# A change to a kernel

A Trainium2 kernel in raw Bass. Each change is traced through the code before it is run; then its result is given, and at the end why.

## The inputs

From the reference program:

~~~python
D_MODEL = 1024
BATCH = 1
SEQ = 1024
DEPTH = 1
CHUNK = 64
Q_BLOCK = 128
SGU_CHUNK = 128
HEAD_DIM = 64
D_ATTN = D_MODEL // 2
N_ATTN_HEADS = D_ATTN // HEAD_DIM
D_SGU = D_MODEL // 2
SGU_GROUP_DIM = 64
N_SGU_GROUPS = D_SGU // SGU_GROUP_DIM
D_MIX = D_ATTN + D_SGU
D_IN = 3 * D_ATTN + N_ATTN_HEADS + 2 * D_SGU
D_FF = -(-8 * D_MODEL // (3 * 256)) * 256
EPS = 1e-6
CTX_LEN = 256
GRID_W = 64
N_HEADS = 16
N_KV_HEADS = 4
GROUP = N_HEADS // N_KV_HEADS
HEAD_DIM_2 = D_MODEL // N_HEADS
ATTN_WIDTH = N_HEADS * HEAD_DIM_2
KV_WIDTH = N_KV_HEADS * HEAD_DIM_2
WINDOW = 128
ROPE_BASE = 10000.0
CONV_WIDTH = D_MODEL
CONV_SIZE = 3
N_EXPERTS = 16
EXPERT_FF = D_MODEL
CAPACITY_FACTOR = 2
N_MOD = 6
IN_WIDTH = ATTN_WIDTH + 2 * KV_WIDTH + 3 * CONV_WIDTH + 2 * D_MODEL
NEG_INF = -1e30
_drawn_inputs = setup_inputs
def setup_inputs(seed=0):
    out = dict(first_inputs(seed))
    for name, value in second_inputs(seed + 1).items():
        if name != "x":
            out[name + "_2"] = value
    return out
def setup_inputs(seed=0):
    import zlib
    import numpy as np
    out = dict(_drawn_inputs(seed))
    spreads = {}
    factors = {'sgu_ln_g': 4.874,
     'sgu_ln_b': 8.0,
     'ctx_2': 20.699,
     'b_mod_2': 3.038,
     'norm1_g_2': 7.39,
     'attn_sink_2': 8.0,
     'norm2_g_2': 51.621,
     'final_norm_g_2': 7.518,
     'c_ctx_2': 5.181,
     'w_proj_attn_2': 3.121}
    for name, (base, spread) in spreads.items():
        noise = np.random.default_rng([zlib.crc32(name.encode()), seed]).standard_normal(out[name].shape)
        drawn = base * np.exp(spread * noise) if base else spread * noise
        out[name] = jnp.asarray(drawn.astype(out[name].dtype))
    for name, factor in factors.items():
        out[name] = (out[name] * factor).astype(out[name].dtype)
    return out
~~~

## The kernel

This version passes the check below. Parts that the changes do not touch are left out, as marked.

~~~python
from contextlib import ExitStack
import numpy as np
import concourse.bass as bass
from concourse import mybir
F32 = mybir.dt.float32
F32R = mybir.dt.float32r
U32 = mybir.dt.uint32
ALU = mybir.AluOpType
ACT = mybir.ActivationFunctionType
AX = mybir.AxisListType
KB = 256
EPS = 1e-6
NEG = -1.0e30
NT = 8
SLAB = 204.25
# ... lines 16 to 22 stand in the diff
    "pool_once": "xt2 gu_sum h_out hx2_last st_sum zmul tn_diff_p y_low_p",
    "rows_dma": "rows_in xrows_in", "grow_dma": "sqrow_a crows_in", "sqrow_dma": "sqrow_b", "x1_dma": "x1_back cx_in",
    "mod_st00": "mod_st00 x2s0", "mod_st01": "mod_st01 x2s1", "mod_st10": "mod_st10 x2s2", "mod_st11": "mod_st11 x2s3",
    "g_st0": "x1s4 x2s4 g_st0", "g_st1": "x1s5 x2s5 g_st1", "g_st2": "x1s6 x2s6 g_st2", "g_st3": "x1s7 x2s7 g_st3",
    "scaled_a": "at_scaled_a zu_scaled_a",
    "scaled_v": "x_scaled at_scaled_v zu_scaled_v xt1_scaled xt1_diff_v",
    "scaled_p": "at_scaled_p xt1_diff_p",
    "high": "x_high at_high zu_high xn2_high h_high md_high tn_high o2_high y_high m2_high xe_high hb_high",
    "low": "x_low at_low zu_low xn2_low h_low o2_low y_low m2_low hb_low xe_low md_low tn_low",
# ... lines 32 to 36 left out
    "pe_route": "a2_turned lg_acc lc_acc x3_turned aff_turned", "act_route": "lg_exp act_table x3T_out_a x3_scaled",
# ... lines 38 to 49 left out
class Marks:
    def __init__(self, new_sem):
        self.new_sem, self.sems, self.count, self.value = new_sem, {}, {}, {}
    def sem(self, name):
        name = SEM_OF.get(name, name)
# ... lines 55 to 57 left out
    def counted(self, name):
        return self.count.get(SEM_OF.get(name, name), 0)
# ... lines 60 to 62 left out
    def then_inc(self, sem, by):
        return self
class Engine:
# ... lines 66 to 68 left out
    def did(self, name, *key):
        return self._counted(name, key, 1)
# ... lines 71 to 74 left out
    def _counted(self, name, key, by):
        m = self.marks
        m.count[SEM_OF.get(name, name)] = m.counted(name) + by
        m.value[(name, *key)] = m.value[(name,)] = m.counted(name)
        return m.sem(name), by
    def wait_ge(self, name, *key):
        m = self.marks
        if self.e is None:
            return
        value = m.value[(name, *key)] if key or name[-1] != "~" else m.counted(name)
        sem = m.sem(name)
        if self.seen.get(sem.name, 0) < value:
            self.e.wait_ge(sem, value)
            self.seen[sem.name] = value
# ... lines 89 to 99 left out
    def matmul(self, o, l, r, first, last, **k):
        return Unsent() if self.e is None else self.e.matmul(o, l, r, start=first, stop=last, **k)
    def transpose(self, o, i, ident):
        return Unsent() if self.e is None else self.e.transpose(o, i, ident)
    def activation(self, o, i, fn, **k):
        return Unsent() if self.e is None else self.e.activation(o, i, fn, **k)
    def tensor_tensor(self, o, a, b, op):
        return Unsent() if self.e is None else self.e.tensor_tensor(o, a, b, op)
    def tensor_scalar(self, o, a, s1, s2, op0, *op1):
        return Unsent() if self.e is None else self.e.tensor_scalar(o, a, s1, s2, op0, *op1)
    def scalar_tensor_tensor(self, o, a, s, b, op0, op1):
        return Unsent() if self.e is None else self.e.scalar_tensor_tensor(out=o, in0=a, scalar=s, in1=b, op0=op0, op1=op1)
    def tensor_tensor_reduce(self, **k):
        return Unsent() if self.e is None else self.e.tensor_tensor_reduce(**k)
    def tensor_tensor_scan(self, *a):
        return Unsent() if self.e is None else self.e.tensor_tensor_scan(*a)
    def tensor_copy(self, o, i):
        return Unsent() if self.e is None else self.e.tensor_copy(o, i)
    def tensor_reduce(self, *a):
        return Unsent() if self.e is None else self.e.tensor_reduce(*a)
    def reciprocal(self, o, i):
        return Unsent() if self.e is None else self.e.reciprocal(o, i)
    def memset(self, o, v):
        return Unsent() if self.e is None else self.e.memset(o, v)
    def affine_select(self, **k):
        return Unsent() if self.e is None else self.e.affine_select(**k)
    def bn_stats(self, o, i):
        return Unsent() if self.e is None else self.e.bn_stats(o, i)
    def bn_aggr(self, o, i):
        return Unsent() if self.e is None else self.e.bn_aggr(o, i)
    def stream_shuffle(self, o, i, order):
        return Unsent() if self.e is None else self.e.stream_shuffle(o, i, order)
    def max(self, o, i):
        return Unsent() if self.e is None else self.e.max(o, i)
# ... lines 134 to 140 left out
        return Unsent() if self.e is None else self.e.dma_start(o, i, accum_op=ALU.add)
# ... lines 142 to 151 left out
def wrows(w, c0, n, k0=0, nk=8):
# ... lines 153 to 155 left out
def half512(h):
    return slice(h * 512, (h + 1) * 512)
# ... lines 158 to 163 left out
):
    ctx = ExitStack()
    with ctx:
# ... lines 167 to 182 left out
        def piece(kb, n, dt):
            at_ = (int(kb * KB), n, dt)
            if at_ not in pieces:
                assert at_[0] + n <= SLAB * KB, (kb, n)
                pieces[at_] = nc.alloc_sbuf_tensor_at(f"m{len(pieces)}", [128, n], dt, offset=base + 4 * at_[0])
            return pieces[at_][:]
# ... lines 189 to 192 left out
        PS = ctx.enter_context(nc.psum_tensor("PS", [128, 8, 512], F32))
# ... lines 194 to 200 left out
        def ar(kb, *dims):
            return shaped(piece(AR0 + kb, int(np.prod(dims)), F32), dims)
        def rr(kb, *dims):
            return shaped(piece(AR0 + kb, int(np.prod(dims)), F32R), dims)
        sil = [ar(152, 512), ar(154, 512)]
# ... lines 206 to 209 left out
        WT = []
# ... lines 211 to 214 left out
        def rows4(w, c0, k0, nk=4, gain=None):
            WT.append(([(whole, wrows(w, c0, 512, k0, nk))], nk, 512, None if gain is None else gain + k0))
        def pair(wa, ca, cb_, gain=None):
# ... lines 218 to 289 left out
        def w_high(act, n):
            if n >= W_END:
                return
            _, nk, cols_, gain = WT[n]
# ... lines 294 to 297 left out
            elif n >= 2:
                act.wait_ge(*w_done.get(n - 2, ("w_low", 0)))
            if gain is None:
                act.activation(H, v, ACT.Copy).then_inc(*act.did("w_high", n))
                return
            act.wait_ge("setup_vec")
            for k in range(nk):
                act.activation(H[:, k, :], v[:, k, :], ACT.Copy, scale=vcol(gain, k, 1)).then_inc(*act.did("w_high", n, k))
            act.named("w_high", n)
        def w_low(dve, n):
            if n >= W_END:
                return
            _, nk, cols_, gain = WT[n]
# ... lines 311 to 337 left out
        def tok_group(pe, n, i, k0, nk, K, lhs, sem, key, freed_by, wk0=0):
# ... lines 339 to 346 left out
        def ps(sem, *key):
            return PS[:, bank_of.get((sem, *key), 0), :]
        def turn4(pe, src, k0, m, sem, key, freed_by):
            b = pe.bank(*freed_by)
            bank_of[(sem, *key)] = b
            for k in range(m):
                t = pe.transpose(PS[:, b, tile128(k)], src[:, tile128(k0 + k)], ident)
            t.then_inc(*pe.did(sem, *key))
        def turned(sem, *key, m=4):
            return ps(sem, *key)[:, 0:m * 128].rearrange("p (k n) -> p k n", n=128)
        ssq, ssum, rs8 = sm(8, 2), sm(8), sm(8)
        one, bfc = sm(1), sm(1)
        def square(act, src, acc, sem, *key, junk=None):
            act.wait_ge("act_junk~")
            act.activation(sil[0] if junk is None else junk, src, ACT.Square, accum_out=acc).then_inc(*act.did("act_junk~", sem, *key))
        def mean_of(dve, ss, n, tag, *key):
            dve.wait_ge("dve_order~")
            dve.tensor_scalar(ss, ss, 1.0 / n, EPS, ALU.mult, ALU.add).then_inc(*dve.did("mean", tag, *key))
        def root_of(act, ss, tag, *key):
            act.wait_ge("mean", tag, *key)
            act.activation(ss, ss, ACT.Sqrt).then_inc(*act.did("root", tag, *key))
        def inverse_of(dve, ss, rs, tag, *key):
            dve.wait_ge("root", tag, *key)
            dve.reciprocal(rs, ss).then_inc(*dve.did("rstd", tag, *key))
        def sums4(dve, h0, two, ss=None, sq=None):
            ss, sq = ssum if ss is None else ss, ssq if sq is None else sq
            s4 = slice(h0, h0 + 4)
            if two:
                dve.tensor_tensor(ss[:, s4], sq[:, s4, 0], sq[:, s4, 1], ALU.add).then_inc(*dve.did("dve_order~"))
            else:
                dve.tensor_copy(ss[:, s4], sq[:, s4, 0]).then_inc(*dve.did("dve_order~"))
# ... lines 378 to 392 left out
        def setup_sp(sp):
            for i in range(NT):
                sp.dma_start(X[:, i, :], x[0, tile128(i), :]).then_inc(*sp.landed(f"x_in{i}", "x"))
# ... lines 396 to 398 left out
        def setup_pool(pool):
            pool.memset(ident, 0.0).then_inc(*pool.did("pool_order~"))
            pool.wait_ge("pool_order~")
            pool.affine_select(out=ident, in_=ident, compare_op=ALU.not_equal, fill=1.0, base=0,
                               pattern=[[-1, 128]], channel_multiplier=1).then_inc(*pool.did("masks", "ident"))
            pool.memset(negm, 0.0).then_inc(*pool.did("pool_order~"))
            pool.wait_ge("pool_order~")
            pool.affine_select(out=negm, in_=negm, compare_op=ALU.is_ge, fill=NEG, base=0,
                               pattern=[[-1, 128]], channel_multiplier=1).then_inc(*pool.did("masks", "negm"))
            pool.memset(one, 1.0).then_inc(*pool.did("masks", "one"))
        def setup_act(act):
            rows = [(mix_norm_g[0], 8), (out_norm_g[0], 8), (ffn_norm_g[0], 8), (c_2[0], 8), (c_ctx_2, 8)]
# ... lines 411 to 417 left out
            act.wait_ge("masks", "one")
            act.activation(tab, one, ACT.Sqrt).then_inc(*act.did("act_table"))
# ... lines 420 to 437 left out
        def x_square(act, i):
            act.wait_ge(f"x_in{i}", "x")
            square(act, X[:, i, :], ssum[:, i:i + 1], "x", i, junk=x_junk)
        def x_highs(act, i):
            for k0 in (0, 4):
                act.wait_ge("x_turned", i, k0)
                act.activation(xh[:, k0:k0 + 4, tile128(i)], turned("x_turned", i, k0), ACT.Copy).then_inc(*act.did("x_high", i, k0))
# ... lines 445 to 449 left out
        def x_scale(dve, j):
            dve.wait_ge("act_junk~", "x", 2 * j + 1)
            mean_of(dve, ssum[:, 2 * j:2 * j + 2], 1024, "x", j)
            inverse_of(dve, ssum[:, 2 * j:2 * j + 2], rs8[:, 2 * j:2 * j + 2], "x", j)
            dve.wait_ge("rstd", "x", j)
            for i in (2 * j, 2 * j + 1):
                dve.tensor_scalar(X[:, i, :], X[:, i, :], rs8[:, i:i + 1], None, ALU.mult).then_inc(*dve.did("x_scaled", i))
        def setup_dve(dve):
            dve.wait_ge("x_in0", "x")
            dve.tensor_tensor_reduce(out=x_junk_v, in0=X[:, 0, :], in1=X[:, 0, :], scale=1.0, scalar=0.0,
                                     op0=ALU.mult, op1=ALU.add, accum_out=ssum[:, 0:1]).then_inc(*dve.did("dve_order~"))
# ... lines 461 to 482 left out
        def setup_pe(pe):
            pe.wait_ge("masks", "ident")
# ... lines 485 to 510 left out
        def q1_evacuate(e, g):
# ... lines 512 to 516 left out
            if e.name == "ACT":
                e.activation(q1_place(g), ps("q1_acc", g), ACT.Copy).then_inc(*e.did("q1_out_a", g))
# ... lines 519 to 554 left out
        def in_act(act):
            w_high(act, W_V)
            act.wait_ge("gate", "min")
            act.activation(fa[0:8], fa[0:8], ACT.Exp).then_inc(*act.did("act_in", "gate_exp"))
            act.wait_ge("act_in", "gate_exp")
            act.activation(fa[0:8], fa[0:8], ACT.Ln, bias=1.0).then_inc(*act.did("act_in", "gate_ln"))
# ... lines 561 to 563 left out
            for i in range(0, NT, 2):
                act.wait_ge("v1_acc", 1, i)
                act.activation(v1[:, i, :], PS[:, i, :], ACT.Copy).then_inc(*act.did("v1_out_a", i))
        def in_dve(dve):
# ... lines 568 to 571 left out
            dve.tensor_scalar(fa[0:8], fz[0:8], -1.0, None, ALU.mult).then_inc(*dve.did("gate", "neg"))
            dve.wait_ge("gate", "neg")
            dve.tensor_tensor(fa[0:8], fa[0:8], fz[0:8], ALU.min).then_inc(*dve.did("gate", "min"))
            w_low(dve, W_V)
            dve.wait_ge("act_in", "gate_ln")
            dve.scalar_tensor_tensor(ctmp[0:8], fz[0:8], 0.0, fa[0:8], ALU.min, ALU.subtract).then_inc(*dve.did("gate", "log"))
            dve.wait_ge("gate", "log")
            dve.wait_ge("masks", "one")
            dve.tensor_tensor_scan(cTk[0:8], one[0:8].to_broadcast([8, 1024]), ctmp[0:8], 0.0, ALU.mult, ALU.add).then_inc(
                *dve.did("gate_c"))
            dve.wait_ge("gate_c")
            dve.tensor_scalar(c8[0:8], cTk[0:8], -8.0, None, ALU.mult).then_inc(*dve.did("gate", "c8"))
# ... lines 584 to 589 left out
        def in_pool(pool):
            pool.wait_ge("gate", "c8")
# ... lines 592 to 702 left out
        def p1_evacuate(e, s, c):
# ... lines 704 to 710 left out
            if e.name == "ACT":
                e.activation(o, p, ACT.Copy).then_inc(*e.did("p1_out_a", s, c))
# ... lines 713 to 722 left out
        def o1_take(act, g):
# ... lines 724 to 726 left out
            act.activation(ot1, PS[:, 7, :], ACT.Copy).then_inc(*act.did("o1_taken", g))
# ... lines 728 to 784 left out
        def attn1_pool(pool):
            for s in range(NS1):
# ... lines 787 to 790 left out
                else:
                    pool.wait_ge(f"cb_in{p % 2}", p)
                    pool.wait_ge("masks", "negm")
# ... lines 794 to 804 left out
        def at_scale(e, i):
            if at_scaler(i) != e.name:
                return
            e.wait_ge("rstd", "at", 0)
            e.wait_ge("rstd", "at", 1)
            if e.name == "ACT":
                e.activation(at8[:, i, :], at8[:, i, :], ACT.Copy, scale=rsa[:, i:i + 1]).then_inc(*e.did("at_scaled_a", i))
# ... lines 812 to 822 left out
        def z_part(pe, s, i, kg):
# ... lines 824 to 830 left out
            t.then_inc(*pe.did("z_acc", s, i, kg))
# ... lines 832 to 860 left out
        def z_act(act):
# ... lines 862 to 874 left out
            for i in range(NT):
                act.wait_ge("at_turned", i)
                act.activation(ma[0][:, :, tile128(i)], turned("at_turned", i), ACT.Copy).then_inc(*act.did("at_high", i))
# ... lines 878 to 882 left out
            for i in range(NT):
                act.wait_ge("z_acc", 1, i, 1)
                act.activation(zu[:, i, :], ps("z_acc", 1, i), ACT.Gelu).then_inc(*act.did("z_out", 1, i))
                if i == 3:
                    act.wait_ge("ws_turned", 0)
                    act.activation(wsT[:, 0:4, :], turned("ws_turned", 0), ACT.Copy).then_inc(*act.did("ws_out_a", 0))
# ... lines 889 to 895 left out
        def z_dve(dve):
            w_low(dve, W_Z + 2)
            o1_scale(dve, 7)
            for h in (1, 0):
                dve.wait_ge("act_junk~", "at", 4 * h + 3)
# ... lines 901 to 913 left out
            dve.tensor_scalar(zr, mvv[:, :, 1], 1.0, EPS, ALU.mult, ALU.add).then_inc(*dve.did("mean", "ln"))
# ... lines 915 to 917 left out
            dve.wait_ge("rstd", "ln")
# ... lines 919 to 928 left out
            dve.tensor_copy(wsT[:, 4:8, :], turned("ws_turned", 4)).then_inc(*dve.did("ws_out_v", 4))
# ... lines 930 to 947 left out
        def merge_pe(pe):
            pe.wait_ge("ws_out_a", 0)
# ... lines 950 to 956 left out
            def wo_group(c, kg, i):
                pe.wait_ge(*(("zu_low", i) if kg else ("at_low", i)))
# ... lines 959 to 985 left out
        def merge_act(act):
# ... lines 987 to 992 left out
            for i in range(0, NT, 2):
                act.wait_ge("rstd", "zu", i // 4)
                act.activation(zu[:, i, :], zu[:, i, :], ACT.Copy, scale=rs8[:, i:i + 1]).then_inc(*act.did("zu_scaled_a", i))
            for i in range(NT):
                act.wait_ge("zu_turned", i)
                act.activation(mz[0][:, :, tile128(i)], turned("zu_turned", i), ACT.Copy).then_inc(*act.did("zu_high", i))
# ... lines 999 to 1726 left out
            dve.scalar_tensor_tensor(q2s[:, s4], q2s[:, s4], 1.0 / 1024, q2e[:, s4], ALU.mult, ALU.add).then_inc(*dve.did("mean", "h2", h))
# ... lines 1728 to 2151 left out
        def st_c11(act, c):
# ... lines 2153 to 2156 left out
            else:
                act.activation(st_dst(c, "11"), ps("st_acc", c, "P2"), ACT.Copy).then_inc(*act.did("st_c11", c))
# ... lines 2159 to 2248 left out
        def residual_norm(dve, i):
            dve.wait_ge("rstd", "x2", 1)
# ... lines 2251 to 2323 left out
        def second_act(act):
# ... lines 2325 to 2328 left out
            act.activation(kc[:, 0, :], ps("kc_acc", 0)[:, 0:256], ACT.Copy).then_inc(*act.did("kc_out_a"))
# ... lines 2330 to 2393 left out
            act.activation(tab, one, ACT.Exp).then_inc(*act.did("act_table"))
# ... lines 2395 to 2552 left out
        def y_high(act, h, k):
# ... lines 2554 to 2562 left out
            act.activation(yh_of(h, k), yl_raw[h][:, k, :], ACT.Copy).then_inc(*act.did("y_high", h, k))
# ... lines 2564 to 2626 left out
        def values2(pe, g):
# ... lines 2628 to 2633 left out
            for n, j in enumerate(ks):
                for a in range(2):
                    vs = slice((2 * pr + a) * 64, (2 * pr + a + 1) * 64)
                    val = vc[:, int(j[1]), vs] if isinstance(j, str) else v2[:, j, vs]
                    rows = PT2[a][:, n, :] if n < 4 else PT5[:, a, :]
# ... lines 2639 to 2661 left out
        def mix_pe(pe):
# ... lines 2663 to 2665 left out
            pe.wait_ge("kc_out_a")
# ... lines 2667 to 2689 left out
        def p2_evacuate(e, s, c):
# ... lines 2691 to 2698 left out
            if e.name == "ACT":
                e.activation(p2_place(s, c), p, ACT.Copy).then_inc(*e.did("p2_out_a", s, c))
            else:
                e.tensor_copy(p2_place(s, c), p).then_inc(*e.did("p2_out_v", s, c))
        def exp2(act, s, a):
# ... lines 2704 to 2709 left out
            act.activation(v, v, ACT.Exp, bias=nms[:, i % 2, h:h + 1], scale=-1.0, accum_out=rsum[:, i % 2, h:h + 1]).then_inc(
                *act.did("s2_exp", s, a))
        def sink_exp(act, g):
            hs = slice(8 * (g % 2), 8 * (g % 2) + 8)
            act.wait_ge("sink_arg", g)
            act.activation(esk[:, hs], esk[:, hs], ACT.Exp).then_inc(*act.did("sink_exp", g))
        def o2_take(act, g):
# ... lines 2717 to 2719 left out
            act.activation(on[g % 2], PS[:, 7, :], ACT.Copy).then_inc(*act.did("o2_taken", g))
# ... lines 2721 to 2742 left out
        def max2(dve, s):
            i, pr, j, heads = step2(s)
            n = 128 * len(keys2(i))
            for a in range(2):
# ... lines 2747 to 2750 left out
                dve.tensor_tensor_reduce(out=S2[s % 3][a][:, 0:n], in0=scores(2 * a)[:, 0:n], in1=(amask if i else amask0)[:, 0:n],
                                         scale=-0.125, scalar=nsink[:, h:h + 1], op0=ALU.add, op1=ALU.min,
                                         accum_out=nms[:, i % 2, h:h + 1]).then_inc(*dve.did("s2_max", s, a))
        def row_sums2(dve, g):
# ... lines 2755 to 2757 left out
            dve.wait_ge("sink_exp", g)
            dve.tensor_tensor(rinv[:, hs], esk[:, hs], rsum[:, i % 2, hs], ALU.add).then_inc(*dve.did("dve_order~"))
            dve.wait_ge("dve_order~")
# ... lines 2761 to 2772 left out
        def mix_dve(dve):
            dve.wait_ge("amask")
            dve.wait_ge("sink_in")
            dve.tensor_scalar(nsink, sinkr, -1.0, None, ALU.mult).then_inc(*dve.did("dve_order~"))
            dve.wait_ge("dve_order~")
# ... lines 2778 to 2862 left out
        def proj_act(act):
            act.wait_ge("pc_acc", 15)
            for h in range(2):
                if h:
                    w_high(act, W_PA + 1)
                for k in range(8):
                    act.wait_ge("o2_out", 8 * h + 6 + k // 4)
                    act.activation(by_tile(oh[:, k, half512(h)]), o2_raw(k, h), ACT.Copy).then_inc(*act.did("o2_high", h, k))
            for n in range(16):
# ... lines 2872 to 2877 left out
                act.activation(m2h[:, n // 2, half512(n % 2)], M_[:, n // 2, half512(n % 2)], ACT.Copy).then_inc(
# ... lines 2879 to 2930 left out
        gated, junk = sil
# ... lines 2932 to 2934 left out
        tab = sm(1)
# ... lines 2936 to 2956 left out
        def x2_tile_load(sp, i):
# ... lines 2958 to 2965 left out
            sp.dma_start(x3b[i % 4], x2_dram[tile128(i), :]).then_inc(*sp.landed(f"x_in{i % 4}", "x2", i))
# ... lines 2967 to 3025 left out
        def out2_act(act):
# ... lines 3027 to 3029 left out
            for what, *part in ROUTE:
                i, *part = part or (0,)
                if what == "out" and part[2] == 8:
                    c = part[0]
                    act.wait_ge("x3_half~", i, c)
                    square(act, x3b[i % 4][:, half512(c)], q3[:, i, c:c + 1], "x3", i, c, junk=junk)
                elif what == "norm":
                    act.wait_ge("mean", "x3", i)
                    act.activation(s3[:, i:i + 1], s3[:, i:i + 1], ACT.Sqrt).then_inc(*act.did("root", "x3", i))
                    if i == 7:
                        act.wait_ge("masks", "one")
                        act.activation(tab, one, ACT.Exp).then_inc(*act.did("act_table"))
                elif what == "turn" and part[0] == 4:
# ... lines 3043 to 3045 left out
                    act.activation(x3T[i % 2][:, 4:8, :], turned("x3_turned", i, 4), ACT.Copy).then_inc(*act.did("x3T_out_a", i, 4))
# ... lines 3047 to 3049 left out
            act.wait_ge("rstd", "x3", 7)
            act.wait_ge(f"xh_st{7 % 3}", 4)
            act.activation(xt3[7 % 3], x3b[7 % 4], ACT.Copy, scale=r3[:, 7:8]).then_inc(*act.did("x3_scaled"))
        def out2_dve(dve):
# ... lines 3054 to 3064 left out
            for what, *part in ROUTE:
                i, *part = part or (0,)
                if what == "out" and part[2] == 8:
# ... lines 3068 to 3073 left out
                    dve.wait_ge(f"x_in{i % 4}", "x2", i)
                    dve.tensor_tensor(xs, xs, gated, ALU.add).then_inc(*dve.did("x3_half~", i, c))
                elif what == "norm":
                    r, x_ = r3[:, i:i + 1], x3b[i % 4]
                    dve.wait_ge("act_junk~", "x3", i, 1)
                    dve.tensor_tensor(s3[:, i:i + 1], q3[:, i, 0:1], q3[:, i, 1:2], ALU.add).then_inc(*dve.did("dve_order~"))
                    mean_of(dve, s3[:, i:i + 1], 1024, "x3", i)
                    inverse_of(dve, s3[:, i:i + 1], r, "x3", i)
                    dve.wait_ge("rstd", "x3", i)
                    if i == 7:
                        continue
# ... lines 3085 to 3088 left out
                    dve.scalar_tensor_tensor(xt3[i % 3], x_, r, A2row, ALU.mult, ALU.mult).then_inc(*dve.did("dve_order~"))
                    dve.wait_ge("dve_order~")
# ... lines 3091 to 3094 left out
                elif what == "turn" and part[0] == 0:
# ... lines 3096 to 3098 left out
                    dve.tensor_copy(x3T[i % 2][:, 0:4, :], turned("x3_turned", i, 0)).then_inc(*dve.did("x3T_out_v", i, 0))
                elif what == "choose":
                    p, l, e = ps("lg_acc", i)[:, 0:16], l3[:, i:i + 1], e3[:, i:i + 1]
                    dve.wait_ge("lg_acc", i)
                    dve.wait_ge("rstd", "x3", i)
# ... lines 3104 to 3106 left out
                    dve.tensor_reduce(l, aff_of(i), AX.X, ALU.max).then_inc(*dve.did("dve_order~"))
                    dve.wait_ge("dve_order~")
                    dve.tensor_scalar(aff_of(i), aff_of(i), l, None, ALU.subtract).then_inc(*dve.did("lg_shifted", i))
                    dve.wait_ge("lg_exp", i)
                    dve.reciprocal(e, e).then_inc(*dve.did("dve_order~"))
                    dve.wait_ge("dve_order~")
                    dve.tensor_scalar(aff_of(i), aff_of(i), e, None, ALU.mult).then_inc(*dve.did("softmax", i))
        def out2_pool(pool):
# ... lines 3115 to 3118 left out
            pool.affine_select(out=jrev, in_=jrev, compare_op=ALU.not_equal, fill=1.0, base=-127,
                               pattern=[[1, 128]], channel_multiplier=1).then_inc(*pool.did("masks", "jrev"))
# ... lines 3121 to 3128 left out
                    pool.wait_ge("pool_order~")
                    pool.tensor_tensor(v, v, sh2row, ALU.add).then_inc(*pool.did("hx2_last"))
                    pool.wait_ge("hx2_last")
                else:
                    pool.wait_ge("hx2", i)
                pool.dma_start(xh_dram[tile128(i), :], xt3[i % 3]).then_inc(*pool.landed(f"xh_st{i % 3}", i))
# ... lines 3135 to 3142 stand in the diff
                elif j >= 0:
                    moe_order.append((what, j, len(EW)))
                    EW += [({"gate": w_exp_gate_2, "up": w_exp_up_2, "down": w_exp_down_2}[what], j, kg) for kg in range(4)]
        NR = 11
        e_places = [0, 8] + [AR0 + 8 * j for j in range(6)] + [AR0 + 140, AR0 + 104, AR0 + 128]
        e_names = ["w_raw0", "w_raw1"] + [f"e_raw{j}" for j in range(2, NR)]
        e_split_places = [32, 16, AR0 + 48, AR0 + 88]
# ... lines 3150 to 3160 stand in the diff
            return ("e_low_p" if n < 4 else "e_low", n)
        def e_load(sp, n):
            if n >= 192:
                return
            if n < 2:
                sp.wait_ge("w_low", W_END - 2 + n)
# ... lines 3167 to 3172 left out
            elif n == 10:
                sp.wait_ge("x3_scaled")
                for s_ in range(4):
                    sp.wait_ge(f"xa_st{s_}")
            elif n > 10:
                sp.wait_ge(*e_low_of(n - NR))
# ... lines 3179 to 3196 stand in the diff
            dve.tensor_tensor(L, e_raw(n), H.bitcast(F32), ALU.subtract).then_inc(*dve.did("e_low", n))
        def e_low_early(pool, n):
            H, L = e_split(n)
            pool.wait_ge("e_high", n)
            pool.tensor_tensor(L, e_raw(n), H.bitcast(F32), ALU.subtract).then_inc(*pool.did("e_low_p", n))
        def router_sp(sp):
            for n in range(8):
                e_load(sp, n)
        def router_pe(pe):
# ... lines 3206 to 3214 left out
            pe.wait_ge("masks", "jrev")
            pe.matmul(PS[:, b, 0:64], jrev, vT, True, True).then_inc(*pe.did("top_reversed"))
        def router_act(act):
            for n in range(4):
                e_high(act, n)
        def router_dve(dve):
            for r_ in range(16):
# ... lines 3222 to 3229 left out
                dve.max(v8, src).then_inc(*dve.did("dve_order~"))
                dve.wait_ge("dve_order~")
                dve.max_index(i8, v8, src).then_inc(*dve.did("dve_order~"))
                if r_ < 15:
                    dve.wait_ge("dve_order~")
                    dve.match_replace(affT[0:32], v8, src, -1.0).then_inc(*dve.did("top", r_))
            dve.wait_ge("dve_order~")
# ... lines 3237 to 3251 left out
            for n in range(4):
                e_low_early(pool, n)
        xg = ar(64, 1024)
        xeh, xel = rr(72, 8, 128), rr(76, 8, 128)
        hb, hbh, hbl = ar(68, 1024), rr(112, 8, 128), rr(116, 8, 128)
        yt = ar(120, 1024)
# ... lines 3258 to 3274 stand in the diff
                if kg == 3:
# ... lines 3276 to 3282 stand in the diff
        def moe_pe(pe):
# ... lines 3284 to 3301 stand in the diff
            pe.wait_ge("xg_in", e)
            for k0 in (0, 4):
                turn4(pe, xg, k0, 4, "xe_turned", (e, k0), ("xe_low", e, k0))
        def turn_x_act(act, e):
            for k0 in (0, 4):
                act.wait_ge("xe_turned", e, k0)
                if e:
                    act.wait_ge("e_out", "up", e - 1, 1)
                act.activation(xeh[:, k0:k0 + 4, :], turned("xe_turned", e, k0), ACT.Copy).then_inc(*act.did("xe_high", e, k0))
        def turn_x_dve(dve, e):
            for k0 in (0, 4):
                dve.wait_ge("xe_high", e, k0)
                dve.tensor_tensor(xel[:, k0:k0 + 4, :], turned("xe_turned", e, k0), xeh[:, k0:k0 + 4, :].bitcast(F32),
                                  ALU.subtract).then_inc(*dve.did("xe_low", e, k0))
# ... lines 3316 to 3322 stand in the diff
                if what == "gate":
                    for c in range(2):
                        act.wait_ge("e_out", "gate", e, c)
                        if e:
                            act.wait_ge("eu_out", e - 1, c)
                        act.activation(sil[c], ps("e_acc", "gate", e, c), ACT.Silu).then_inc(*act.did("eg_out", e, c))
                elif what == "turn_x" and e < 16:
# ... lines 3330 to 3362 stand in the diff
                        dve.wait_ge(f"xa_st{s_}")
                    for c in range(2):
                        dve.wait_ge("e_out", "down", e, c)
                        if e:
# ... lines 3367 to 3372 stand in the diff
            pool.indirect_dma_start(xg, None, xh_dram,
                                    bass.IndirectOffsetOnAxis(ap=idxT[:, e:e + 1].bitcast(U32), axis=0)).then_inc(
                *pool.landed("xg_in", e))
        def moe_pool(pool):
            pool.wait_ge("idx_out")
            for s_ in range(4):
# ... lines 3379 to 3383 left out
            for what, e, n in moe_order:
                if what == "turn_x" and e < 15:
                    gather(pool, e + 1)
                elif what == "down" and e < 15:
# ... lines 3388 to 3390 left out
                    pool.indirect_dma_start(xa_dram, bass.IndirectOffsetOnAxis(ap=idxT[:, e:e + 1].bitcast(U32), axis=0),
                                            yt, None, compute_op=ALU.add).then_inc(*pool.landed("sc_st", e))
        XF = [ar(kb, 1024) for kb in (24, 28, 32, 36, 40, 44, 140, 144)]
        fg, xf_junk, row_junk = ar(80, 1024), ar(124, 1024), ar(136, 1024)
        rows, ssr, rsr = xg, sm(2), sm(1)
        def final_sp(sp):
# ... lines 3397 to 3404 stand in the diff
            for i in range(NT):
                sp.wait_ge("y_out_f", i)
# ... lines 3407 to 3424 stand in the diff
            dve.scalar_tensor_tensor(yt[:, half512(c)], ps("e_acc", "down", 15, c), gates[:, 15:16],
                                     g2row[:, half512(c)], ALU.mult, ALU.mult).then_inc(*dve.did("ey_out", 15, c))
# ... lines 3427 to 3452 stand in the diff
            pool.indirect_dma_start(rows, None, xa_dram,
# ... lines 3454 to 3459 stand in the diff
        def run_sp(sp):
            setup_sp(sp)
            in_sp(sp)
            merge_sp(sp)
            ffn_sp(sp)
# ... lines 3465 to 3585 left out
~~~

## The check

Each version is built for the chip and then run in the instruction-level simulator with its race detector on. The run must end, and the outputs must be finite and agree with the reference within bounds. A version can fail by a data race, a semaphore race, a deadlock, NaN or inf, wrong values, a read of memory that it has not written, or a refusal by the build. The simulator fills memory that was never written with NaN and refuses most reads of bytes that still belong to an earlier tile.

## Change 1, to the kernel above

~~~diff
--- before.py
+++ after.py
@@ -16,7 +16,7 @@
 AR0 = 48
 SHARED = {
     "pe_once": "f_acc vec_turned kc_acc ws_turned sg_acc top_turned top_reversed tn_turned pc_acc",
-    "act_once": "act_in kc_out_a ws_out_a sink_exp",
+    "act_once": "act_in kc_out_a ws_out_a sink_exp rows_out",
     "dve_once": "setup_bs setup_vec gate gate_c kc_out_v ws_masked ws_out_v zb_clear rows_sum rows_gain "
                 "st_sum_v softmax lg_raw lg_shifted lc_out wr_gain sh2_spread a2_cols top top_idf top_taken chosen idx_out "
                 "cx_scaled cx_shifted xt2_scaled x2_last",
@@ -3135,8 +3135,14 @@
         EW, moe_order = [], []
         for e_ in range(16):
             steps = [("gate", e_), ("up", e_), ("turn_x", e_ + 1), ("down", e_ - 1), ("turn_h", e_)]
-            if e_ == 15:
-                steps = [("gate", 15), ("down", 14), ("up", 15), ("turn_h", 15), ("down", 15)]
+            if e_ == 0:
+                steps = [("gate", 0), ("up", 0), ("turn_x", 1)]
+            elif e_ == 1:
+                steps = [("gate", 1), ("turn_h", 0), ("up", 1), ("turn_x", 2), ("down", 0), ("turn_h", 1)]
+            elif e_ == 14:
+                steps = [("gate", 14), ("down", 13), ("up", 14), ("down", 14)]
+            elif e_ == 15:
+                steps = [("gate", 15), ("up", 15), ("down", 15)]
             for what, j in steps:
                 if what in ("turn_x", "turn_h"):
                     moe_order.append((what, j, None))
@@ -3150,11 +3156,6 @@
         def e_raw(n):
             return piece(e_places[n % NR], 2048, F32).rearrange("p (k n) -> p k n", n=1024)
         def e_split(n):
-            if n == 190:
-                return piece(e_places[9], 2048, F32R).rearrange("p (k n) -> p k n", n=1024), piece(
-                    e_places[10], 2048, F32R).rearrange("p (k n) -> p k n", n=1024)
-            if n == 191:
-                n = 190
             s = piece(e_split_places[n % 4], 4096, F32R)
             return tuple(s[:, o:o + 2048].rearrange("p (k n) -> p k n", n=1024) for o in (0, 2048))
         def e_low_of(n):
@@ -3179,18 +3180,16 @@
             w, e, kg = EW[n]
             sp.dma_start(e_raw(n), wrows(w[0, e], 0, 1024, 2 * kg, 2)).then_inc(*sp.landed(e_names[n % NR], "e", n))
         def e_high(act, n):
-            if n >= 192:
+            if n >= 190:
                 return
             act.wait_ge(e_names[n % NR], "e", n)
             if n < 4:
                 act.wait_ge("o2p_acc", 7, 1)
-            elif n == 190:
-                act.wait_ge("e_low", 186)
             else:
-                act.wait_ge(*e_freed(n - 4 - (n == 191)))
+                act.wait_ge(*e_freed(n - 4))
             act.activation(e_split(n)[0], e_raw(n), ACT.Copy).then_inc(*act.did("e_high", n))
         def e_low(dve, n):
-            if n >= 192:
+            if n >= 190:
                 return
             H, L = e_split(n)
             dve.wait_ge("e_high", n)
@@ -3258,17 +3257,26 @@
         def moe_sp(sp):
             for n in range(8, 192):
                 e_load(sp, n)
+        hb_turned_late = ar(118, 4, 128)
+        BY_TILE = [(kg, c) for kg in range(4) for c in range(2)]
+        UP_14 = [(0, 0), (1, 0), (2, 0), (0, 1), (1, 1), (3, 0), (2, 1), (3, 1)]
+        UP_15 = [(0, 0), (1, 0), (2, 0), (0, 1), (3, 0), (1, 1), (2, 1), (3, 1)]
+        DOWN_15 = [(0, 0), (0, 1), (1, 0), (1, 1), (2, 0), (3, 0), (2, 1), (3, 1)]
         def expert_product(pe, n, lhs, what, e, freed_by):
             banks = [pe.bank(freed_by, e, c) for c in range(2)]
             for c in range(2):
                 bank_of["e_acc", what, e, c] = banks[c]
-            last = (what, e) == ("down", 15)
-            for kg, c in [(0, 0), (0, 1), (1, 0), (1, 1), (2, 0), (3, 0), (2, 1), (3, 1)] if last else [
-                    (kg, c) for kg in range(4) for c in range(2)]:
+            order = {("up", 14): UP_14, ("up", 15): UP_15, ("down", 15): DOWN_15}.get((what, e), BY_TILE)
+            for kg, c in order:
+                if what == "gate" and e == 0:
+                    pe.wait_ge("xe_low", e, kg // 2 * 4)
+                if what == "down" and e >= 14 and (e, kg // 2) != (15, 1):
+                    pe.wait_ge("hb_low", e, kg // 2 * 4)
+                if (what, e) == ("down", 15) and kg >= 2:
+                    last_product(pe, n + kg, banks[c], kg, c)
+                    continue
                 H, L = e_split(n + kg)
                 pe.wait_ge(*e_low_of(n + kg))
-                if last:
-                    pe.wait_ge("hb_low", e, kg // 2 * 4)
                 for k in range(2):
                     l = lhs[0][:, 2 * kg + k, :], lhs[1][:, 2 * kg + k, :]
                     t = mm3(pe, PS[:, banks[c], :], l, (H[:, k, half512(c)], L[:, k, half512(c)]), kg + k == 0, kg + k == 4)
@@ -3276,7 +3284,21 @@
                     t.then_inc(*pe.did("e_out", what, e, c))
                 elif c == 1:
                     t.then_inc(*pe.did("e_acc", n + kg))
+                if (what, e, kg, c) == ("up", 15, 1, 1):
+                    turn_h_pe(pe, 15, 0)
+                elif (what, e, kg, c) == ("down", 15, 0, 1):
+                    turn_h_pe(pe, 15, 4)
             w_freed[n + 3] = ("e_out", what, e, 1)
+        def last_product(pe, n, b, kg, c):
+            pe.wait_ge(e_names[n % NR], "e", n)
+            pe.wait_ge("hb_high", 15, 4)
+            for k in range(2):
+                t = pe.matmul(PS[:, b, :], hb_turned_late[:, 2 * kg + k - 4, :], e_raw(n)[:, k, half512(c)], False, kg + k == 4)
+            if kg == 3:
+                t.then_inc(*pe.did("e_out", "down", 15, c))
+        def turn_h_pe(pe, e, k0):
+            pe.wait_ge("eu_out", e, k0 // 4)
+            turn4(pe, hb, k0, 4, "hb_turned", (e, k0), ("hb_high", 15, 4) if (e, k0) == (15, 4) else ("hb_low", e, k0))
         w_freed = {}
         def e_freed(n):
             return w_freed.get(n, ("e_acc", n))
@@ -3284,18 +3306,22 @@
             turn_x_pe(pe, 0)
             for what, e, n in moe_order:
                 if what == "gate":
-                    pe.wait_ge("xe_low", e, 4)
+                    if e:
+                        pe.wait_ge("xe_low", e, 4)
                     expert_product(pe, n, (xeh, xel), "gate", e, "eg_out")
                 elif what == "up":
                     expert_product(pe, n, (xeh, xel), "up", e, "eu_out")
+                    if e == 14:
+                        turn_h_pe(pe, 14, 0)
+                        turn_x_pe(pe, 15)
+                        turn_h_pe(pe, 14, 4)
                 elif what == "turn_x" and e < 16:
                     turn_x_pe(pe, e)
                 elif what == "turn_h":
                     for k0 in (0, 4):
-                        pe.wait_ge("eu_out", e, k0 // 4)
-                        turn4(pe, hb, k0, 4, "hb_turned", (e, k0), ("hb_low", e, k0))
+                        turn_h_pe(pe, e, k0)
                 elif what == "down":
-                    if e < 15:
+                    if e < 14:
                         pe.wait_ge("hb_low", e, 4)
                     expert_product(pe, n, (hbh, hbl), "down", e, "ey_out")
         def turn_x_pe(pe, e):
@@ -3316,7 +3342,33 @@
         def moe_act(act):
             turn_x_act(act, 0)
             for what, e, n in moe_order:
-                if n is not None:
+                if (what, e) == ("up", 14):
+                    for n_ in range(n + 3, n + 6):
+                        e_high(act, n_)
+                    hb_round(act, 14, 0)
+                    e_high(act, n + 6)
+                    hb_round(act, 14, 4)
+                    e_high(act, n + 7)
+                    turn_x_act(act, 15)
+                elif (what, e) == ("down", 14):
+                    for n_ in range(n + 4, n + 7):
+                        e_high(act, n_)
+                elif (what, e) == ("up", 15):
+                    act.wait_ge("eg_out", 15, 1)
+                    act.wait_ge("masks", "one")
+                    act.activation(tab, one, ACT.Sqrt).then_inc(*act.did("act_table"))
+                    e_high(act, n + 3)
+                    final_square(act, 0)
+                    final_square(act, 1)
+                    e_high(act, n + 4)
+                    hb_round(act, 15, 0)
+                    e_high(act, n + 5)
+                    root_of(act, ssum[:, 0:2], "f", 0)
+                    final_square(act, 2)
+                    final_square(act, 3)
+                elif (what, e) == ("down", 15):
+                    hb_round(act, 15, 4)
+                elif n is not None:
                     for n_ in range(n, n + 4):
                         if n_:
                             e_high(act, n_ + 3)
@@ -3330,33 +3382,51 @@
                     turn_x_act(act, e)
                 elif what == "turn_h":
                     for k0 in (0, 4):
-                        act.wait_ge("hb_turned", e, k0)
-                        if e:
-                            act.wait_ge("e_out", "down", e - 1, 1)
-                        act.activation(hbh[:, k0:k0 + 4, :], turned("hb_turned", e, k0), ACT.Copy).then_inc(*act.did("hb_high", e, k0))
+                        hb_round(act, e, k0)
+        def hb_round(act, e, k0):
+            act.wait_ge("hb_turned", e, k0)
+            if e:
+                act.wait_ge("e_out", "down", e - 1, 1)
+            act.activation(hb_turned_late if (e, k0) == (15, 4) else hbh[:, k0:k0 + 4, :], turned("hb_turned", e, k0),
+                           ACT.Copy).then_inc(*act.did("hb_high", e, k0))
         def moe_dve(dve):
             turn_x_dve(dve, 0)
             for what, e, n in moe_order:
-                if n is not None:
+                if (what, e) == ("up", 14):
+                    e_low(dve, n + 3)
+                    e_low(dve, n + 4)
+                    hidden(dve, 14, 0)
+                    hidden(dve, 14, 1)
+                    hb_rest(dve, 14, 0)
+                    e_low(dve, n + 5)
+                    hb_rest(dve, 14, 4)
+                    e_low(dve, n + 6)
+                    e_low(dve, n + 7)
+                    turn_x_dve(dve, 15)
+                elif (what, e) == ("down", 14):
+                    for n_ in range(n + 4, n + 7):
+                        e_low(dve, n_)
+                elif (what, e) == ("up", 15):
+                    e_low(dve, n + 3)
+                    hidden(dve, 15, 0)
+                    e_low(dve, n + 4)
+                    hb_rest(dve, 15, 0)
+                    final_mean(dve, 0)
+                    hidden(dve, 15, 1)
+                    e_low(dve, n + 5)
+                    final_scale(dve, 0)
+                elif n is not None:
                     for n_ in range(n, n + 4):
-                        if n_ and n_ + 3 != 191:
+                        if n_:
                             e_low(dve, n_ + 3)
-                if what == "up":
+                if what == "up" and e < 14:
                     for c in range(2):
-                        dve.wait_ge("e_out", "up", e, c)
-                        dve.wait_ge("eg_out", e, c)
-                        if e:
-                            dve.wait_ge("hb_turned", e - 1, 4)
-                        dve.tensor_tensor(hb[:, half512(c)], ps("e_acc", "up", e, c), sil[c], ALU.mult).then_inc(*dve.did("eu_out", e, c))
+                        hidden(dve, e, c)
                 elif what == "turn_x" and e < 16:
                     turn_x_dve(dve, e)
                 elif what == "turn_h":
                     for k0 in (0, 4):
-                        dve.wait_ge("hb_high", e, k0)
-                        dve.tensor_tensor(hbl[:, k0:k0 + 4, :], turned("hb_turned", e, k0), hbh[:, k0:k0 + 4, :].bitcast(F32),
-                                          ALU.subtract).then_inc(*dve.did("hb_low", e, k0))
-                    if e == 15:
-                        e_low(dve, 191)
+                        hb_rest(dve, e, k0)
                 elif what == "down" and e < 15:
                     dve.wait_ge("grows_in")
                     for s_ in range(4):
@@ -3367,6 +3437,16 @@
                             dve.wait_ge("sc_st", e - 1)
                         dve.scalar_tensor_tensor(yt[:, half512(c)], ps("e_acc", "down", e, c), gates[:, e:e + 1],
                                                  g2row[:, half512(c)], ALU.mult, ALU.mult).then_inc(*dve.did("ey_out", e, c))
+        def hidden(dve, e, c):
+            dve.wait_ge("e_out", "up", e, c)
+            dve.wait_ge("eg_out", e, c)
+            if e:
+                dve.wait_ge("hb_turned", e - 1, 4)
+            dve.tensor_tensor(hb[:, half512(c)], ps("e_acc", "up", e, c), sil[c], ALU.mult).then_inc(*dve.did("eu_out", e, c))
+        def hb_rest(dve, e, k0):
+            dve.wait_ge("hb_high", e, k0)
+            dve.tensor_tensor(hbl[:, k0:k0 + 4, :], turned("hb_turned", e, k0), hbh[:, k0:k0 + 4, :].bitcast(F32),
+                              ALU.subtract).then_inc(*dve.did("hb_low", e, k0))
         def gather(pool, e):
             if e:
                 pool.wait_ge("xe_turned", e - 1, 4)
@@ -3397,8 +3477,6 @@
             sp.wait_ge("hx2_last")
             sp.dma_start(fg, final_norm_g_2.partition_broadcast(128)).then_inc(*sp.landed("fg_in"))
             sp.wait_ge("sc_st", 14)
-            for n in range(181, 192):
-                sp.wait_ge(e_names[n % NR], "e", n)
             for i in range(NT):
                 sp.wait_ge("e_low", 181 + i // 2)
                 sp.dma_start(XF[i], xa_dram[tile128(i), :]).then_inc(*sp.landed(f"x_in{i}", "f"))
@@ -3407,18 +3485,22 @@
                 sp.dma_start(out[0, tile128(i), :], XF[i]).then_inc(*sp.landed("out_st"))
             sp.wait_ge("out_st")
             sp.wait_ge("sc_st", "out")
+        def final_square(act, i):
+            act.wait_ge(f"x_in{i}", "f")
+            square(act, XF[i], ssum[:, i:i + 1], "f", i, junk=xf_junk)
         def final_act(act):
-            act.wait_ge("masks", "one")
-            act.activation(tab, one, ACT.Sqrt).then_inc(*act.did("act_table"))
-            for j in range(4):
-                for i in (2 * j, 2 * j + 1):
-                    act.wait_ge(f"x_in{i}", "f")
-                    square(act, XF[i], ssum[:, i:i + 1], "f", i, junk=xf_junk)
+            root_of(act, ssum[:, 2:4], "f", 1)
+            for j in (2, 3):
+                final_square(act, 2 * j)
+                final_square(act, 2 * j + 1)
                 root_of(act, ssum[:, 2 * j:2 * j + 2], "f", j)
             for c in range(2):
                 act.wait_ge("row_sum", c)
                 square(act, rows[:, half512(c)], ssr[:, c:c + 1], "r", c, junk=row_junk[:, half512(c)])
-            root_of(act, ssr[:, 0:1], "r")
+            root_of(act, ssr[:, 1:2], "r")
+            act.wait_ge("row_sum", "gain")
+            act.wait_ge("rstd", "r")
+            act.activation(rows[:, 0:512], rows[:, 0:512], ACT.Copy, scale=rsr[:, 0:1]).then_inc(*act.did("rows_out"))
         def last_rows(dve, c):
             dve.wait_ge("e_out", "down", 15, c)
             dve.wait_ge("sc_st", 14)
@@ -3427,26 +3509,35 @@
             dve.wait_ge("ey_out", 15, c)
             dve.wait_ge("xg_in", "rows")
             dve.tensor_tensor(rows[:, half512(c)], rows[:, half512(c)], yt[:, half512(c)], ALU.add).then_inc(*dve.did("row_sum", c))
+        def final_mean(dve, j):
+            i = 2 * j
+            dve.wait_ge("act_junk~", "f", i + 1)
+            mean_of(dve, ssum[:, i:i + 2], 1024, "f", j)
+            inverse_of(dve, ssum[:, i:i + 2], rs8[:, i:i + 2], "f", j)
+        def final_scale(dve, j):
+            dve.wait_ge("fg_in")
+            dve.wait_ge("rstd", "f", j)
+            for t in (2 * j, 2 * j + 1):
+                dve.scalar_tensor_tensor(XF[t], XF[t], rs8[:, t:t + 1], fg, ALU.mult, ALU.mult).then_inc(*dve.did("y_out_f", t))
         def final_dve(dve):
-            dve.wait_ge("fg_in")
-            for j in range(4):
-                i = 2 * j
-                dve.wait_ge("act_junk~", "f", i + 1)
-                mean_of(dve, ssum[:, i:i + 2], 1024, "f", j)
-                inverse_of(dve, ssum[:, i:i + 2], rs8[:, i:i + 2], "f", j)
-                dve.wait_ge("rstd", "f", j)
-                for t in (i, i + 1):
-                    dve.scalar_tensor_tensor(XF[t], XF[t], rs8[:, t:t + 1], fg, ALU.mult, ALU.mult).then_inc(
-                        *dve.did("y_out_f", t))
-                if j == 2:
-                    last_rows(dve, 0)
+            final_mean(dve, 1)
+            final_scale(dve, 1)
+            final_mean(dve, 2)
+            final_scale(dve, 2)
+            last_rows(dve, 0)
+            final_mean(dve, 3)
+            dve.wait_ge("act_junk~", "r", 0)
+            dve.tensor_scalar(ssr[:, 0:1], ssr[:, 0:1], 1.0 / 1024, EPS, ALU.mult, ALU.add).then_inc(*dve.did("dve_order~"))
+            dve.tensor_tensor(rows[:, 0:512], rows[:, 0:512], fg[:, 0:512], ALU.mult).then_inc(*dve.did("row_sum", "gain"))
+            final_scale(dve, 3)
             last_rows(dve, 1)
             dve.wait_ge("act_junk~", "r", 1)
-            dve.tensor_tensor(ssr[:, 0:1], ssr[:, 0:1], ssr[:, 1:2], ALU.add).then_inc(*dve.did("dve_order~"))
-            mean_of(dve, ssr[:, 0:1], 1024, "r")
-            inverse_of(dve, ssr[:, 0:1], rsr, "r")
+            dve.wait_ge("dve_order~")
+            dve.tensor_scalar(ssr[:, 1:2], ssr[:, 1:2], 1.0 / 1024, ssr[:, 0:1], ALU.mult, ALU.add).then_inc(*dve.did("mean", "r"))
+            inverse_of(dve, ssr[:, 1:2], rsr, "r")
             dve.wait_ge("rstd", "r")
-            dve.scalar_tensor_tensor(rows, rows, rsr, fg, ALU.mult, ALU.mult).then_inc(*dve.did("y_out_f", "rows"))
+            dve.scalar_tensor_tensor(rows[:, 512:1024], rows[:, 512:1024], rsr, fg[:, 512:1024], ALU.mult, ALU.mult).then_inc(
+                *dve.did("y_out_f", "rows"))
         def final_pool(pool):
             pool.wait_ge("xe_turned", 15, 4)
             pool.wait_ge("sc_st", 14)
@@ -3454,6 +3545,7 @@
                                     bass.IndirectOffsetOnAxis(ap=idxT[:, 15:16].bitcast(U32), axis=0)).then_inc(
                 *pool.landed("xg_in", "rows"))
             pool.wait_ge("y_out_f", "rows")
+            pool.wait_ge("rows_out")
             pool.wait_ge("out_st")
             pool.indirect_dma_start(out[0], bass.IndirectOffsetOnAxis(ap=idxT[:, 15:16].bitcast(U32), axis=0),
                                     rows, None).then_inc(*pool.landed("sc_st", "out"))
~~~

### Trace

1. Hunks in order.
- SHARED: `rows_out` joins the ACT-only `act_once`.
- `moe_order`: new step lists for experts 0, 1, 14 and 15.
- `e_split`, `e_high`, `e_low`: tiles 190 and 191 are no longer split.
- `hb_turned_late` at ar 118; orders `UP_14`, `UP_15`, `DOWN_15`; plain fp32 `last_product`; transposes issued inside products.
- `moe_pe`, `moe_act`, `moe_dve`: hand-ordered steps for the last experts. Helpers `hb_round`, `hidden`, `hb_rest`.
- `final_sp`: waits on landings 181 to 191 go.
- `final_act`, `final_dve`: tile pairs 0 and 1 start early, and the row norm is split by halves (`ssr`, `rsr`, `rows`, `row_sum "gain"`).
- `final_pool`: extra wait on `rows_out`.

2. Tile numbers. Expert 0 has gate 0, up 4; expert 1 has gate 8, up 12, down-0 16; for e from 2 to 13, gate is 12e-4. Expert 13 has 152, 156, 160. Expert 14 has gate 164, down-13 168, up 172, down 176. Expert 15 has 180, 184, 188. The total is 192, matching `range(8, 192)`.

3. Is every split made once? A general step covers n+3 to n+6. Down-13 ends at 174. Up-14 makes 175 to 179 on both engines, down-14 180 to 182, gate 15 183 to 186, up-15 187 to 189. For ("down", 15) DVE calls `e_low` on 191 to 194, all stopped by `if n >= 190`. No gap and no repeat.

4. Early change, expert 1: gate 1, turn_h 0, up 1, turn_x 2, down 0, turn_h 1. `hidden(1)` waits `hb_turned` 0,4, which PE issues before up 1. Silu of gate 1 waits `eu_out` 0, issued by DVE in up 0. `hb_round(1)` waits `e_out` down 0. `gather(2)` hangs on turn_x 1 and `gather(15)` on turn_x 14, both still listed. Gate 0 waits `xe_low` 0,0 for kg 0,1 and 0,4 for kg 2,3. No cycle.

5. Product orders. In all three lists each c meets kg 0,1,2,3 in order, so the first flag comes first in its bank and `kg + k == 4` last. `e_acc` increments at c == 1, after (kg,0) in every list; the Trainium skill says MATMULs start and complete in program order. So `e_freed` still means both halves are read.

6. Up 14. ACT: 175, 176 (freed 172 after (0,1)), 177 (freed 173), then `hb_round(14, 0)`. PE needs only splits up to 175 for this product, and DVE makes 175 and 176 before `hidden`. PE turns h14_0 after `eu_out` 14,0, then x15, then h14_4 after `eu_out` 14,1. DVE `hb_rest(14, 0)` waits ACT's rounding, which waits only PE and `e_out` down 13. `e_high(179)` waits `e_out` up 14,1, already behind PE. `turn_x_act(15)` waits that same product before overwriting `xeh`. Everything moves.

7. Up 15 and down 15 by hand. DVE `e_low(187)` lets PE finish (3,0); DVE `hidden(15, 0)` follows; PE passes (1,1), then waits `eu_out` 15,0 and turns h15_0. ACT meanwhile squares XF 0 and 1, rounds 188, then hb 15,0. DVE: 188, `hb_rest(15, 0)`, `final_mean(0)`, which waits root f,0. ACT reaches that root after `e_high(189)`, which needs `e_acc` 185, signalled at (1,1). PE runs (2,1), (3,1) on existing splits 186 and 187. DVE `hidden(15, 1)` then serves h15_4 after down (0,1). PE (2,0) waits `hb_high` 15,4, produced after ACT's squares 2 and 3. No backward edge.

8. Could ACT's early squares hang on SP? XF loads wait `sc_st` 14 and `e_low` 181 to 184. `ey_out` 14 comes in DVE's down-14 step, before gate 15; 183 and 184 come in gate 15. SP's last load 191 waits `e_low` 180. All precede up 15 on DVE.

9. Do XF loads overwrite live tiles? XF0,1 at ar 24..32 is place 5, and 181 % 11 = 5. XF2,3 at 32..40 is place 6 (182), XF4,5 at 40..48 is place 7 (183), XF6,7 at 140..148 is place 8 (184). `e_low` follows `e_high`, so both raw readers are finished. Tiles 185 to 191 lie at places 9, 10, 0, 1, 2, 3, 4. `xf_junk` 124..128 misses `yt` 120..124 and place 10 at 128..136. `row_junk` 136..140 ends where place 8 starts. Closed.

10. Was a removed SP landing wait needed for a semaphore? Landings 181 to 189 are waited by `e_high`, and 190, 191 by `last_product`. Whether lines 32 to 36 share these names is not shown. The remaining printed waits leave every landing observed before its data is used.

11. `hb_turned_late` at ar 118..120 is `hbl[:, 4:8]`. The last PE reads of it are in down 14; `hb_round(15, 4)` waits `e_out` down 14,1. DVE `hb_rest(15, 0)` touches only 116..118, and `hb_rest(15, 4)` is never called. `last_product` indices 2*kg+k-4 give 0..3. Both operands are fp32, 128 by 128 and 128 by 512, into one bank: within the Trainium skill's TensorE limit of 512 output columns. It accumulates with flag False after kg 0 and 1 started the bank. For kg 3 the `e_out` mark is made; `continue` skips the split path.

12. Banks. `pe.bank` is left out. Taking it as a rotation over eight: up14 (2), h14_0, x15 (2), h14_4, down14 (2). Gate 15 reuses up14's; up15 reuses h14_0 and x15_0; h15_0 reuses x15_4; down15 reuses h14_4 and down14 c0; h15_4 reuses down14 c1. Each is freed by a DVE mark already issued earlier. A transpose inside a product lands in another bank under that rotation.

13. Row norm. `row_sum` counts relative to its start: half 0, gain, half 1 = 1, 2, 3. ACT waits 1, then 3, then gain (already seen), so gain has finished. DVE multiplies `rows[:, 0:512]` by `fg` only after `act_junk~` r,0, so the square has read the ungained row. `ssr0/1024 + EPS` is awaited through `dve_order~` before it becomes a pointer scalar, which answers the skill's warning about a stale [P,1] operand. ssr1/1024 plus that is the full mean plus EPS. Root and reciprocal work on `ssr[:, 1:2]`; `rsr` is awaited as `rstd r` by both engines. ACT scales half 0, DVE half 1 with gain and rsr. Pool waits `y_out_f rows`, `rows_out` and `out_st`.

14. Final order. `final_mean(1)` needs root f,1, the first line of `final_act`, after hb 15,4 was rounded; its input was turned after DVE's `hidden(15, 1)`. Root f,3 needs `final_mean(3)`, which follows `last_rows(0)`; ACT waits `row_sum` 0 only after that root, and `last_rows(0)` needs PE and Pool's gather, not ACT's later work. `fg_in` is waited in `final_scale(0)` before any gain. `y_out_f` rises 0..7, then rows.

15. ACT functions: the Sqrt dummy comes after `eg_out` 15,1, the last Silu; Copy, Square and Sqrt follow. `tab` and `one` existed before.

16. Weighing: no printed line gives a cycle, an unordered access or a wrong term. The riskiest access is `hb_turned_late` over `hbl`, closed by `act.wait_ge("e_out", "down", e - 1, 1)`. Residual doubt lies in the unseen bank routine and semaphore sharing. The forecast is a pass.

Verdict before the run: it passes the check (chance of passing: 85 in 100).

### Result

The version passed the check.

## Why change 1 passed

A near version deadlocked:

~~~text
DeadlockException: Deadlock detected!
simulate(): machine quiescent with 10 timeline(s) still parked — deadlock:
  Core 0: DVE waits for ACT, ACT waits for DVE.
  Core 0: DVE is stuck at I-11803 (TensorTensor, kernel.py:107): s_e_high (Sem143) is 188 and must be >= 189. ACT I-6282 (Activation, kernel.py:105) would add 1, but comes 2 instructions after I-6279, where ACT is stuck; 1 more instruction would add to it.
  Core 0: ACT is stuck at I-6279 (Activation, kernel.py:105): s_mean (Sem146) is 24 and must be >= 25. DVE I-11807 (TensorScalarPtr, kernel.py:109) would add 1, but comes 2 instructions after I-11803, where DVE is stuck; 4 more instructions would add to it.
[cut]
~~~

From that version to this one:

~~~diff
--- before.py
+++ after.py
@@ -3361,11 +3361,10 @@
                     final_square(act, 0)
                     final_square(act, 1)
-                    root_of(act, ssum[:, 0:2], "f", 0)
                     e_high(act, n + 4)
                     hb_round(act, 15, 0)
                     e_high(act, n + 5)
+                    root_of(act, ssum[:, 0:2], "f", 0)
                     final_square(act, 2)
                     final_square(act, 3)
-                    root_of(act, ssum[:, 2:4], "f", 1)
                 elif (what, e) == ("down", 15):
                     hb_round(act, 15, 4)
@@ -3491,4 +3490,5 @@
             square(act, XF[i], ssum[:, i:i + 1], "f", i, junk=xf_junk)
         def final_act(act):
+            root_of(act, ssum[:, 2:4], "f", 1)
             for j in (2, 3):
                 final_square(act, 2 * j)
~~~

The fragile place is expert 15's ("up", 15) step (n = 184), where ACT and DVE wait on each other in turn. DVE's program is `e_low(dve, n + 4)`, `hb_rest(dve, 15, 0)`, `final_mean(dve, 0)`. So the first mean comes only after tile 188 has been rounded by ACT.

In the near version ACT issued `root_of(act, ssum[:, 0:2], "f", 0)` before `e_high(act, n + 4)`. `root_of` waits `mean`. The message names both sides: DVE stands at I-11803 with `s_e_high` at 188 and needing 189, the mark of `e_high(188)`. ACT stands at I-6279 with `s_mean` at 24 and needing 25. ACT's mark comes after its stop, and DVE's mean, I-11807, comes after its own.

In the passing version the root follows `e_high(act, n + 4)`, `hb_round(act, 15, 0)` and `e_high(act, n + 5)`. The two DVE calls quoted ahead of `final_mean(dve, 0)` then need nothing behind the root. `e_high(189)` itself needs the landing of raw tile 189 and `e_acc` 185, which PE signals at (1, 1) of `UP_15`.

Moving root "f", 1 into `final_act` broke no cycle by the printed code: `final_mean(1)` needs nothing from `hb_round(15, 4)`. That move alone was not run. The deciding rule comes from the code and the message: on in-order engines, a wait must not precede the increment that its partner needs first.

The trace in hindsight. The forecast was right. Step 7 decided it: it placed the root after `e_high(189)` and put `final_mean(0)` behind 188 and `hb_rest(15, 0)` on DVE, which is the order the near version broke. Step 14 did the same for root f,1. Step 16 named `hb_turned_late` as the riskiest access, which the near run does not touch; the wait order was the nearer danger.

Step 12 assumed a rotation over eight banks in the left-out `pe.bank`, and step 10 left semaphore sharing open. The pass shows that neither made this simulated run fail; it does not prove the rotation, and it settles nothing about the chip.

To carry over. When tail work such as a norm's root is moved into the middle of a pipelined step, write both engines' programs side by side and check that the partner can reach the awaited increment without anything placed behind the wait.
